# A change to a kernel

A Trainium2 kernel in raw Bass. Each change is traced through the code before it is run; then its result is given, and at the end why.

## The inputs

From the reference program:

~~~python
D_MODEL = 1024
BATCH = 1
SEQ = 512
DEPTH = 2
DEC_BATCH = 8
DEC_SEQ = 1
PAST_LEN = 2048
PAGE_SIZE = 128
N_EVEN = (DEPTH + 1) // 2
N_ODD = DEPTH // 2
HG_HEADS = 4
HG_DK = 128
HG_DV = 128
HG_CHUNK = 64
MLA_HEADS = 4
Q_LORA = 384
KV_LORA = 256
NOPE_DIM = 128
ROPE_DIM = 64
V_DIM = 128
ROPE_THETA = 10000.0
MLA_SCALE = (NOPE_DIM + ROPE_DIM) ** -0.5
Q_BLOCK = 128
CONV_DIM = D_MODEL
CONV_WIDTH = 31
PEER_HEADS = 8
N_KEYS = 128
N_EXPERTS = N_KEYS * N_KEYS
PEER_DK = 256
PEER_HALF = PEER_DK // 2
PEER_TOPK = 16
PEER_BLOCK = 256
DN_ALPHA = (2 * DEPTH) ** 0.25
DN_BETA = (8 * DEPTH) ** -0.25
LN_EPS = 1e-5
RMS_EPS = 1e-6
HG_QK_W = HG_HEADS * HG_DK
HG_V_W = HG_HEADS * HG_DV
MIX_IN_SIZES = (HG_QK_W, HG_QK_W, HG_V_W, HG_V_W, Q_LORA, KV_LORA, ROPE_DIM)
MIX_IN = sum(MIX_IN_SIZES)
SPLIT_POINTS = [int(v) for v in np.cumsum(MIX_IN_SIZES)[:-1]]
MIX_OUT = HG_V_W + MLA_HEADS * V_DIM
kernel_name = 'hybrid_hgrn2_mla_conformer_peer_step'
~~~

The reference program's inputs, by name, type and shape:

~~~text
x_prompt: float32 [1, 512, 1024]
x_sample: float32 [8, 1, 1024]
cache_mla_latent: float32 [1, 160, 128, 256]
cache_mla_krope: float32 [1, 160, 128, 64]
state_hgrn: float32 [1, 8, 4, 128, 128]
state_conv: float32 [1, 8, 30, 1024]
page_table: int32 [8, 16]
hg_lb_logits: float32 [3, 512]
mix_w_in: float32 [1, 1024, 2752]
mla_q_norm: float32 [1, 384]
mla_w_uq: float32 [1, 384, 768]
mla_kv_norm: float32 [1, 256]
mla_w_ukv: float32 [1, 256, 4, 256]
hg_out_norm: float32 [1, 128]
mix_w_out: float32 [1, 1024, 1024]
conv_w_pw1: float32 [1, 1024, 2048]
conv_b_pw1: float32 [1, 2048]
conv_w_dw: float32 [1, 31, 1024]
conv_b_dw: float32 [1, 1024]
conv_ln_g: float32 [1, 1024]
conv_ln_b: float32 [1, 1024]
conv_w_pw2: float32 [1, 1024, 1024]
conv_b_pw2: float32 [1, 1024]
peer_w_q: float32 [2, 1024, 2048]
peer_sub_keys: float32 [2, 2, 8, 128, 128]
peer_u: float32 [2, 16384, 1024]
peer_v: float32 [2, 16384, 1024]
ln_g: float32 [2, 2, 1024]
ln_b: float32 [2, 2, 1024]
~~~

## The kernel

This version passes the check below. Parts that the changes do not touch are left out, as marked.

~~~python
from contextlib import ExitStack
import concourse.bass as bass
import numpy as np
from concourse import mybir
F32 = mybir.dt.float32
F32R = mybir.dt.float32r
U32 = mybir.dt.uint32
I32 = mybir.dt.int32
ALU = mybir.AluOpType
ACT = mybir.ActivationFunctionType
AX = mybir.AxisListType
P = 128
D = 1024
KC = D // P
TP, TS = 512, 8
T = TP + TS
TH = T // 2
TW = (4 * TH + 63) // 64 * 16
TT, NT = 128, 5
NP = NT - 1
# ... lines 21 to 23 left out
QC, CC = QL // P, KVL // P
PAST, PAGE = 2048, 128
NPG = PAST // PAGE
POOL_PAGES = 160
MIX = 4 * H + QC + CC + 1
CW = 31
PH = 8
NK = 128
HP = 2 * PH
TOPK = 16
CANDA, CANDB = 4, 12
NCAND = CANDA * 16 + CANDB * 4
NEG = -3.0e38
ALPHA = 4.0 ** 0.25
SCALE = float(128 + ROPE) ** -0.5
LN_EPS, RMS_EPS = 1e-5, 1e-6
LEVELS = 8
GB = 8
NG = NK // GB
QT = 32
TD = 416
TG = T - TD
NQ = TD // QT
PT = TT // QT
BT = 8
FIND, PLAIN, BATCHES = 16, 4, TT // BT
PER_TILE = PLAIN + BATCHES
# ... lines 51 to 61 stand in the diff
for _name, _n in (("ln_g00", KC), ("ln_g01", KC), ("ln_g10", KC), ("ln_g11", KC),
                  ("ln_b00", KC), ("ln_b01", KC), ("ln_b10", KC), ("ln_b11", KC),
                  ("b_pw1", 2 * KC), ("b_dw", KC), ("cln_g", KC), ("cln_b", KC), ("b_pw2", KC),
                  ("q_norm", QC), ("kv_norm", CC), ("out_norm", 1), ("lb", 3 * H), ("w_dw", CW * KC)):
    VEC[_name] = _at
    _at += _n
NVEC = _at
def bc(ap, axis, n):
    a = ap.unsqueeze(axis)
    shape = list(a.shape)
    shape[axis] = n
    return a.broadcast_to(shape)
def halves(ap):
    return ap.rearrange("p (a t) -> p a t", a=2)
def wait(eng, sem, value):
    eng.wait_ge(sem, value)
    if not isinstance(value, int):
        eng.nop(nofuse=True)
class Chain:
    def __init__(self, eng, sem):
        self.eng, self.sem, self.n = eng, sem, 0
    def __call__(self, ins, base=0):
        self.n += 1
        ins.then_inc(self.sem, 1)
        wait(self.eng, self.sem, base + self.n)
class Stage:
# ... lines 88 to 97 left out
    def sb(self, name, shape, dt=F32, align=None):
        if align and self.nc.sbuf_base % align:
            self.sb(name + "_gap", [P, (align - self.nc.sbuf_base % align) // 4])
        return self.ctx.enter_context(self.nc.sbuf_tensor(f"{self.name}_{name}", shape, dt))
    def sem(self, name):
        self.sems.append(self.nc.alloc_semaphore(name=f"{self.name}_{name}"))
        return self.sems[-1]
# ... lines 105 to 117 left out
def load_constants(nc, a, k, arrive):
    with Stage(nc, "load") as s:
        zeroed = s.sem("zeroed")
        filled = s.sem("filled")
        with s.block() as block:
# ... lines 123 to 130 left out
            def _(v):
                v.memset(k.mean_d[:], 1.0 / D)
# ... lines 133 to 142 left out
def linear(nc, k, name, w, rhs, out, m, kc, residual=False, bias=None, arrive=None):
    with Stage(nc, name) as s:
# ... lines 145 to 147 left out
        rhs_h = s.sb("rhs_h", [P, kc, 2, TW], F32R, align=64)
        rhs_l = s.sb("rhs_l", [P, kc, 2, TW], F32R, align=64)
        landed = [s.sem(f"landed{b}") for b in range(2)]
# ... lines 151 to 157 left out
        with s.block() as block:
            @block.sync
            def _(sp):
                for b in range(2):
                    sp.sem_inc(landed[b], 16)
                with sp.Fori(0, m // 2 - 1) as i:
                    for b in range(2):
                        wait(sp, slab_split, 2 * i + b + 1)
                        sp.dma_start(slab[:, b], w[bass.ds(2 * i + 2 + b, 1)].rearrange("o p k m -> (o p) k m")
                                     ).then_inc(landed[b], 16)
# ... lines 168 to 185 left out
            def _(act):
                def high(i, b):
                    act.wait_ge(landed[b], 16 * i + 16)
                    act.activation(slab_h[:, b], slab[:, b], ACT.Copy).then_inc(slab_high, 1)
# ... lines 190 to 192 left out
                for c in range(kc):
                    if arrive:
                        act.wait_ge(arrive.rows[c], 16)
                    act.activation(rhs_h[:, c, :, 0:TH], halves(rhs[:, c]), ACT.Copy).then_inc(rhs_high, 1)
                if residual:
                    act.activation(out[:], k.x[:], ACT.Copy, scale=ALPHA).then_inc(scaled, 1)
# ... lines 199 to 206 left out
            def _(v):
                def low(i, b):
                    v.wait_ge(slab_high, 2 * i + b + 1)
                    v.tensor_tensor(slab_l[:, b], slab[:, b], slab_h[:, b].bitcast(F32), ALU.subtract
                                    ).then_inc(slab_split, 1)
                def collect(i, b):
                    o = halves(out[:, bass.ds(2 * i + b, 1), :].rearrange("p o t -> p (o t)"))
                    banks = k.ps[:, 2 * b:2 * b + 2, 0:TH]
                    v.wait_ge(summed, 2 * i + b + 1)
                    if bias is not None:
                        at = VEC[bias] + 2 * i + b
                        ins = v.scalar_tensor_tensor(o, banks, k.vec[:, bass.ds(at, 1)], o, ALU.add, ALU.add)
# ... lines 219 to 225 left out
                for c in range(kc):
                    v.wait_ge(rhs_high, c + 1)
                    v.tensor_tensor(rhs_l[:, c, :, 0:TH], halves(rhs[:, c]), rhs_h[:, c, :, 0:TH].bitcast(F32), ALU.subtract).then_inc(rhs_split, 1)
# ... lines 229 to 243 left out
def layer_norm(nc, k, name, r, g, b, out, func, ahead=(), store=None):
    with Stage(nc, name) as s:
# ... lines 246 to 261 left out
        with s.block() as block:
# ... lines 263 to 288 left out
            def _(v):
                chain = Chain(v, link)
                def centre(h):
                    v.wait_ge(mean_ready, h + 1)
                    for c in range(0, KC, 2):
                        rh = r[:, c:c + 2, part[h]]
                        v.tensor_tensor(rh, rh, bc(k.ps[:, h, 0:TH], 1, 2), ALU.subtract).then_inc(centred, 1)
# ... lines 296 to 325 left out
        def sb(name, shape, dt=F32):
            return ctx.enter_context(nc.sbuf_tensor(name, shape, dt))
# ... lines 328 to 333 left out
        self.ring = sb("ring", [P, 2, KC, P])
# ... lines 335 to 338 left out
def recurrence(nc, k, a, proj, cat):
    ON_ACT = 5
    with Stage(nc, "rec") as s:
# ... lines 342 to 358 left out
        landed = s.sem("landed")
# ... lines 360 to 384 left out
        with s.block() as block:
            @block.sync
            def _(sp):
                sp.dma_start(masks[:], a["masks"]).then_inc(landed, 16)
# ... lines 389 to 405 left out
            def _(act):
# ... lines 407 to 411 left out
                for n in range(0, TS, 2):
                    act.wait_ge(v_spread, n + 2)
                    act.activation(spread[:, n:n + 2].rearrange("p n h d -> p n (h d)"), k.ps[:, n:n + 2, :], ACT.Copy
# ... lines 415 to 418 left out
                for n in range(TS):
                    for h in range(H):
                        ins = act.activation(one[:, n, h], one[:, n, h], ACT.Copy, scale=fs[:, h, n:n + 1])
                    ins.then_inc(scaled, 1)
                act.wait_ge(level_read, ON_ACT)
                for level in range(ON_ACT, LEVELS):
# ... lines 425 to 427 left out
                    for b in range(0, CL, 2 * m):
                        rows, cols = slice(b, b + m), slice(b + m, b + 2 * m)
                        new = k.ps[rows, bank:bank + 4, :].rearrange("s h (c t) -> s (h c) t", t=CL)
                        ins = act.activation(attn[rows].rearrange("s h c t -> s (h c) t")[:, :, cols], new[:, :, cols], ACT.Copy)
                    ins.then_inc(act_read, 1)
                act.wait_ge(turned, 2)
                act.activation(kt[:, 2:4].rearrange("s h c d -> s h (c d)"), k.ps[:, 2:4, :], ACT.Copy).then_inc(kt_act, 1)
                for c in range(NCH):
                    act.wait_ge(chunk_ready, c + 1)
                    act.activation(cat[:, 0:H, c * CL:(c + 1) * CL], k.ps[:, 4 + c, :].rearrange("p (h t) -> p h t", h=H), ACT.Copy)
            @block.vector
            def _(v):
# ... lines 440 to 443 left out
                v.tensor_tensor(lb[:, 0:3], logit, bc(lb[:, 3], 1, 3), ALU.subtract).then_inc(lb_m, 1)
# ... lines 445 to 473 left out
                for level in range(1, LEVELS + 1):
# ... lines 475 to 495 left out
                    if level == 1:
                        v.wait_ge(cleared, 1)
                        v.wait_ge(landed, 16)
# ... lines 499 to 673 left out
def latent_queries(nc, k, a, proj, wuq, wuk, qabs, qpe, kpe, ckv, pages, ct0, landed):
    with Stage(nc, "lq") as s:
# ... lines 676 to 689 left out
        with s.block() as block:
            @block.sync
            def _(sp):
# ... lines 693 to 696 left out
                fetch_pages(sp, a, pages, ct0, 0, landed[0])
# ... lines 698 to 756 left out
def fetch_pages(sp, a, pages, ct, n, landed):
    UNR = 4
    with sp.Fori(0, NPG // UNR) as p:
        page = [sp.value_load(pages[0:1, bass.ds(UNR * p + (NPG * n + j), 1)], min_val=0, max_val=POOL_PAGES - 1)
                for j in range(UNR)]
        for j in range(UNR):
            sp.dma_start(ct[:, bass.ds(UNR * p + j, 1)].rearrange("k o f -> k (o f)"),
                         a["cache"][bass.ds(page[j], 1)].rearrange("o k f -> (o k) f")).then_inc(landed, 16)
def attention(nc, k, a, qabs, qpe, kpe, ckv, proj, pages, ct0, landed):
# ... lines 766 to 781 left out
    with Stage(nc, "pa") as s:
# ... lines 783 to 834 left out
        S, PT, R, SC, TR, O = 0, 1, 2, 3, 5, 7
        with s.block() as block:
# ... lines 837 to 843 left out
            def _(sp):
                for n in range(1, TS):
                    if n >= 2:
                        sp.wait_ge(weighed, n - 1)
                    fetch_pages(sp, a, pages, ct[n % 2], n, landed[n % 2])
            @block.tensor
            def _(pe):
# ... lines 851 to 860 left out
                def sample_scores(n):
                    pe.wait_ge(landed[n % 2], 16 * NPG * (n // 2 + 1))
# ... lines 863 to 944 left out
            def _(v):
# ... lines 946 to 1017 left out
                v.tensor_tensor(w8[:, 0:NGR], sm, bc(m8[:], 1, NGR), ALU.subtract)
                v.tensor_tensor(w8[:, NGR], new8[:], m8[:], ALU.subtract).then_inc(w_shifted, 1)
# ... lines 1020 to 1038 left out
            def _(act):
# ... lines 1040 to 1049 left out
                for n in range(TS):
# ... lines 1051 to 1058 left out
                    act.activation(spt, k.ps[:, PT, :], ACT.Copy).then_inc(spt_ready, 1)
# ... lines 1060 to 1064 left out
def latent_values(nc, k, a, olat, cat):
    with Stage(nc, "lv") as s:
        w = s.sb("w", [P, H, CC, P])
        landed = s.sem("landed")
        fetched = s.sem("fetched")
        ready = s.sem("ready")
        with s.block() as block:
            @block.sync
            def _(sp):
                sp.dma_start(w[:], a["w_uv"]).then_inc(landed, 16)
                load_ahead(sp, slabs(k, a["w_mix_out"]), fetched)
            @block.tensor
            def _(pe):
                pe.wait_ge(landed, 16)
# ... lines 1079 to 1089 left out
def mixer(nc, k, a, proj, r, arrive):
    with Stage(nc, "mixer") as s:
# ... lines 1092 to 1094 left out
        with Stage(nc, "mla") as t:
# ... lines 1096 to 1101 left out
            landed = [t.sem(f"landed{b}") for b in range(2)]
            with Stage(nc, "uq") as u:
# ... lines 1104 to 1106 left out
                latent_queries(nc, k, a, proj, wuq, wuk, qabs, qpe, kpe, ckv, pages, ct0, landed)
            olat = proj[:, 0:H * CC].rearrange("p (h c) t -> p h c t", h=H)
            attention(nc, k, a, qabs, qpe, kpe, ckv, proj, pages, ct0, landed)
            latent_values(nc, k, a, olat, cat)
        linear(nc, k, "mix_out", a["w_mix_out"], cat, r, KC, KC, residual=True)
class Overlay:
    def __init__(self, nc, s, name, size):
        self.nc, self.name = nc, f"{s.name}_{name}"
        self.at = (nc.sbuf_base + 63) // 64 * 64
        self.end = self.at + size
        s.sb(name, [P, size // 4 + 16])
    def row(self):
        return Row(self)
class Row:
    def __init__(self, over):
        self.over, self.at = over, over.at
    def sb(self, name, shape, dt=F32):
        n = 4
        for d in shape[1:]:
            n *= d
        t = self.over.nc.alloc_sbuf_tensor_at(f"{self.over.name}_{name}", shape, dt, offset=self.at)
        self.at += (n + 31) // 32 * 32
        assert self.at <= self.over.end, (name, self.at - self.over.end)
        return t
def peer_layer(nc, k, a, layer):
    with Stage(nc, f"peer{layer}") as s:
        over = Overlay(nc, s, "x_then_r", KC * 2 * TW * 4)
        xh = over.row().sb("xh", [P, KC, 2, TW], F32R)
        r = over.row().sb("r", [P, KC, T])
        peer_experts(nc, k, a, layer, xh, r)
        layer_norm(nc, k, f"ln{layer}1", r, f"ln_g{layer}1", f"ln_b{layer}1", k.x, ACT.Identity,
# ... lines 1138 to 1144 stand in the diff
        crest = s.sb("crest", [TT, PH, NCAND])
        best = s.sb("best", [TT, PH, TOPK])
        expd = s.sb("expd", [TT, PH, TOPK])
        pos = s.sb("pos", [TT, PH, TOPK], U32)
        part = s.sb("part", [TT, PH, TOPK], U32)
        shift = s.sb("shift", [TT, 2, PH, TOPK], U32)
        is_b = s.sb("is_b", [TT, PH, TOPK])
        ra = s.sb("ra", [TT, PH, TOPK])
        rb = s.sb("rb", [TT, PH, TOPK])
        pick = s.sb("pick", [TT, PH * TOPK, TOPK])
        ijg = s.sb("ijg", [TT, 3, PH * TOPK])
        total = s.sb("total", [TT, PH])
        cols = s.sb("cols", [P, 3, TT])
        number = s.sb("number", [TT, P])
        token = s.sb("token", [TT, 1])
        pair_of = s.sb("pair_of", [TT, P])
        v_idx = s.sb("v_idx", [TT, P], U32)
        h_idx = s.sb("h_idx", [TT, P], U32)
        gate_of = s.sb("gate_of", [TT, P])
        picked = s.sb("picked", [TT, P])
# ... lines 1165 to 1171 stand in the diff
        ranks = first.sb("ranks", [TT, NT, HP, TOPK])
        rows = over.row().sb("rows", [TT, RING, D])
        over = Overlay(nc, s, "over_a", 16384)
        first = over.row()
        onej = first.sb("onej", [P, 2, BT, NK])
        onei = first.sb("onei", [P, 2, BT, NK])
        then = over.row()
        gated = then.sb("gated", [P, TP])
        ah = then.sb("ah", [P, 2, TP], F32R)
        al = then.sb("al", [P, 2, TP], F32R)
        over = Overlay(nc, s, "over_b", 33280)
        first = over.row()
        slab_h = first.sb("slab_h", [P, 2, KC, P], F32R)
        slab_l = first.sb("slab_l", [P, 2, KC, P], F32R)
        keys = first.sb("keys", [P, HP, NK])
        q = first.sb("q", [P, 2, NT * TT])
        rest = first.sb("rest", [TT, NT, NK])
        top = first.sb("top", [TT, NT, TOPK])
        topi = first.sb("topi", [TT, NT, TOPK], U32)
        then = over.row()
        g = then.sb("g", [P, 2, NK, QT])
        gg = g[:].rearrange("p a (q i) t -> p a q (i t)", q=NK // GB).rearrange("p a q (i t) -> p a q i t", i=GB)
        y_turn = k.ps[:, 4:6, :].rearrange("p b (c t) -> p b c t", c=4)
        slab = k.ring
        wq = a["peer_wq"][layer]
        hidden_of = [k.ps[:, 2 * b:2 * b + 2, 0:TH] for b in range(2)]
        q_of = k.ps[:, 4:6, 0:TH]
        score = (k.ps[0:TT, 6:8, :].rearrange("t a n -> t (a n)")[:, 0:NT * NK].rearrange("t (n m) -> t n m", m=NK))
        chunks = (4, 5, 6, 7, 0, 1, 2, 3)
        gates_of = (a["gates"].rearrange("g n j i t -> (g n j i t)")[0:NG * NK * GB * TD]
                    .rearrange("(g j q i t) -> g j q i t", g=NG, q=NQ, j=NK, i=GB))
        turn = k.ps[:, 6, 0:3 * TT].rearrange("p (c t) -> p c t", c=3)
        iota16 = k.iota[0:TT, 0:TOPK]
        keys_landed = s.sem("keys_landed")
        slab_landed = [s.sem(f"slab_landed{b}") for b in range(2)]
        slab_high = s.sem("slab_high")
        slab_split = s.sem("slab_split")
        x_high = s.sem("x_high")
        x_split = s.sem("x_split")
        summed = s.sem("summed")
        q_cleared = s.sem("q_cleared")
# ... lines 1213 to 1219 stand in the diff
        gelu_ready = s.sem("gelu_ready")
        hid_stored = [s.sem(f"hid_stored{b}") for b in range(4)]
        link = s.sem("link")
        elink = s.sem("elink")
        centred = s.sem("centred")
        exped = s.sem("exped")
        ijg_ready = s.sem("ijg_ready")
        turned = s.sem("turned")
        cols_ready = s.sem("cols_ready")
        cols_copied = s.sem("cols_copied")
        one_made = s.sem("one_made")
        one_ready = s.sem("one_ready")
        g_ready = s.sem("g_ready")
        g_free = s.sem("g_free")
        g_stored = [s.sem(f"g_stored{b}") for b in range(2)]
        idx_ready = s.sem("idx_ready")
        idx_made = s.sem("idx_made")
        rows_landed = [s.sem(f"rows_landed{b}") for b in range(RING)]
        picked_landed = [s.sem(f"picked_landed{b}") for b in range(2)]
        weight_made = s.sem("weight_made")
        pick_done = s.sem("pick_done")
        y_turned = s.sem("y_turned")
        bank_read = s.sem("bank_read")
        g_landed = [s.sem(f"g_landed{b}") for b in range(2)]
        hid_landed = [s.sem(f"hid_landed{b}") for b in range(4)]
        gated_ready = s.sem("gated_ready")
        a_high = s.sem("a_high")
        a_ready = s.sem("a_ready")
        chunk_done = s.sem("chunk_done")
        with s.block() as block:
# ... lines 1250 to 1262 stand in the diff
                                 ).then_inc(hid_stored[b % 4], 16)
                def store_gates(piece, par, c):
                    n = NG // 4
                    if c == 0:
                        wait(sp, g_free, 2 * PT * piece + 2 * PT + 2)
                    sp.dma_start(gates_of[n * c:n * c + n, :, bass.ds(piece, 1)].rearrange("g j o i t -> j g (o i t)"),
                                 g[:, par, n * GB * c:n * GB * (c + 1)].rearrange("j (g i) t -> j g (i t)", i=GB)
                                 ).then_inc(g_stored[par], 16)
                def load_gates(grp, par, c):
                    q0, q1 = SHARES[c]
                    sp.dma_start(gg[:, par, q0:q1].rearrange("j q i t -> j (q i t)"),
                                 gates_of[bass.ds(grp, 1), :, q0:q1].rearrange("o j q i t -> (o j) (q i t)")
                                 ).then_inc(g_landed[par], 16)
                def load_hid(m, b):
                    if isinstance(m, int) and m < 4:
                        sp.wait_ge(hid_stored[b % 4], 16 * (NK // 4) + 16)
                    else:
                        wait(sp, gated_ready, m - 3)
                    sp.dma_start(act[:, b % 4, 0:TD], a["hidden"][bass.ds(m, 1), :, 0:TD].rearrange("o p t -> (o p) t")
                                 ).then_inc(hid_landed[b % 4], 16)
                for b in range(2):
# ... lines 1284 to 1291 stand in the diff
                    if slabs_left:
                        wait(sp, slab_split, n + 1)
                        sp.dma_start(slab[:, b % 2], wq[bass.ds(n + 2, 1)].rearrange("o p k m -> (o p) k m")
                                     ).then_inc(slab_landed[b % 2], 16)
                    load(n + LOAD, b + LOAD)
                    store(n, b)
                with sp.Fori(0, HP // 4 - 1) as i:
                    for b in range(4):
                        find(i, b)
                for b in range(4):
                    find(HP // 4 - 1, b, b < 2)
                def plain(n, b):
                    load(n + LOAD, b + LOAD)
                    store(n, b)
                with sp.Fori(FIND // 4, ONES // 4) as i:
                    for b in range(4):
                        plain(4 * i + b, b)
                for b in range(4):
                    plain(ONES + b, b)
                def tile(t, batches):
                    first = ONES + PER_TILE * t + PLAIN
                    pieces = batches // PT
                    for v in range(pieces):
                        for b in range(PT):
                            plain(first + PT * v + b, b)
                            if v:
                                store_gates(PT * t + v - 1, (v - 1) % 2, b)
# ... lines 1319 to 1324 left out
                for n in range(TAIL + PLAIN, NK):
                    if n + LOAD < NK:
                        load(n + LOAD, n + LOAD)
                    else:
                        load_v(n + LOAD - NK, n + LOAD)
# ... lines 1330 to 1338 left out
                def out(grp, par, b, last=False):
# ... lines 1340 to 1342 left out
                    if not last or b + LOAD < GB:
                        load_v(m + LOAD, b + LOAD)
                def refill(grp, par, c):
                    wait(sp, gated_ready, GB * (grp + 1))
# ... lines 1347 to 1360 left out
                    if b < 4:
                        refill(NG - 3, 1, b)
                    out(NG - 2, 0, b)
                for b in range(GB):
                    out(NG - 1, 1, b, True)
            @block.gpsimd
            def _(pool):
                def fetch_hidden(n):
                    pool.indirect_dma_start(
                        out=picked[0:TG, n:n + 1], out_offset=None, in_=a["hidden"].rearrange("n e (t o) -> (n e t) o", o=1),
                        in_offset=bass.IndirectOffsetOnAxis(ap=h_idx[0:TG, n:n + 1], axis=0),
                    ).then_inc(picked_landed[n // 8 % 2], 16)
                def fetch_row(n):
                    pool.indirect_dma_start(
                        out=rows[0:TG, n % RING], out_offset=None, in_=a["peer_v"].rearrange("i e d -> (i e) d"),
                        in_offset=bass.IndirectOffsetOnAxis(ap=v_idx[0:TG, n:n + 1], axis=0),
                    ).then_inc(rows_landed[n % RING], 16)
                pool.wait_ge(idx_ready, 1)
                for b in range(4):
                    pool.wait_ge(hid_stored[b], 16 * (NK // 4) + 16)
                for n in range(8):
                    fetch_hidden(n)
                pool.wait_ge(block_done, NK)
                for n in range(RING):
                    fetch_row(n)
                for n in range(8, 16):
# ... lines 1387 to 1393 stand in the diff
                    pool.wait_ge(rows_landed[b], 16 * P // RING)
                for b in range(2):
                    pool.wait_ge(picked_landed[b], 16 * P // 2)
            @block.tensor
            def _(pe):
                def project(s, b, first=False):
                    pe.wait_ge(slab_split, s + 1)
                    pe.wait_ge(q_copied, s + 1)
                    for h in range(2):
                        for c in range(KC):
                            if first and h == 0:
                                pe.wait_ge(x_split, c + 1)
                            pe.matmul(q_of[:, h], slab_l[:, b % 2, c], xh[:, c, h, 0:TH], start=(c == 0), stop=False)
                            pe.matmul(q_of[:, h], slab_h[:, b % 2, c], xl[:, c, h, 0:TH], start=False, stop=False)
                            mm = pe.matmul(q_of[:, h], slab_h[:, b % 2, c], xh[:, c, h, 0:TH], start=False, stop=(c == KC - 1))
                    mm.then_inc(summed, 1)
                def scores(s, b):
                    pe.wait_ge(q_copied, s + 2)
                    pe.wait_ge(score_free, s + 1)
                    for t in range(NT):
                        mm = pe.matmul(score[:, t], q[:, b % 2, STARTS[t]:STARTS[t] + TT],
                                       keys[:, bass.ds(s, 1), :].rearrange("p o n -> p (o n)"), start=True, stop=True)
                    mm.then_inc(score_ready, 1)
                def hidden(n, b):
                    pe.wait_ge(split_done, n + 1)
                    pe.wait_ge(gelu_ready, n + 1)
                    for h in range(2):
                        o = hidden_of[b % 2][:, h]
                        for c in range(KC):
                            pe.matmul(o, ul[:, b % 4, c], xh[:, c, h, 0:TH], start=(c == 0), stop=False)
                            pe.matmul(o, uh[:, b % 4, c], xl[:, c, h, 0:TH], start=False, stop=False)
                            mm = pe.matmul(o, uh[:, b % 4, c], xh[:, c, h, 0:TH], start=False, stop=(c == KC - 1))
# ... lines 1426 to 1443 left out
                with pe.Fori(0, HP // 4 - 1) as i:
# ... lines 1445 to 1448 left out
                for b in range(HP - 4, HP):
                    if b + 1 < HP:
# ... lines 1451 to 1471 left out
                def out(m, b, first=False, last=False):
                    pe.wait_ge(split_done, NK + m + 1)
                    pe.wait_ge(a_ready, m + 1)
                    for c in chunks:
                        if first and c in (0, 2):
                            pe.wait_ge(gelu_ready, NK + 1 + c // 2)
                        o = k.ps[:, c, 0:TD]
                        pe.matmul(o, ul[:, b % 4, c], ah[:, b % 2, 0:TD], start=first, stop=False)
                        pe.matmul(o, uh[:, b % 4, c], al[:, b % 2, 0:TD], start=False, stop=False)
                        mm = pe.matmul(o, uh[:, b % 4, c], ah[:, b % 2, 0:TD], start=False, stop=last)
                        if last:
                            mm.then_inc(chunk_done, 1)
                    if not last:
                        mm.then_inc(block_done, 1)
                pe.wait_ge(g_free, 2 * ((NP - 1) * BATCHES + LAST) + 2)
                for m in range(4):
                    out(m, m, m == 0)
                with pe.Fori(1, NK // 4 - 1) as i:
                    for b in range(4):
                        out(4 * i + b, b)
                for m in range(NK - 4, NK):
                    out(m, m, False, m == NK - 1)
                pe.wait_ge(pick_done, P)
                pe.wait_ge(bank_read, 2)
                for c in range(KC):
                    mm = pe.transpose(y_turn[:, c // 4, c % 4, 0:TG], acc[0:TG, c * P:(c + 1) * P], k.ident[0:TG, 0:TG])
                mm.then_inc(y_turned, 1)
            @block.scalar
            def _(act_e):
                def slab_top(s, b):
                    act_e.wait_ge(slab_landed[b % 2], 8 * (s - b % 2) + 16)
                    if not isinstance(s, int) or s >= 2:
# ... lines 1504 to 1513 stand in the diff
                    act_e.activation(halves(act[:, b % 4]), hidden_of[b % 2], ACT.Gelu).then_inc(gelu_ready, 1)
                def copy_q(s, b):
                    act_e.wait_ge(summed, s + 1)
                    act_e.wait_ge(score_ready, s + 1)
                    act_e.activation(halves(q[:, b % 2, 0:T]), q_of, ACT.Copy).then_inc(q_copied, 1)
                def copy_gates(n, b, v):
                    for m in range(2):
                        act_e.wait_ge(g_ready, 2 * n + m + 5)
                        at = BT * (b % PT) + 4 * m
                        act_e.activation(g[:, v % 2, :, at:at + 4], k.ps[:, 4 + m, :].rearrange("j (t i) -> j i t", t=4), ACT.Copy
                                         ).then_inc(g_free, 1)
                act_e.sem_inc(q_copied, 1)
                act_e.sem_inc(score_ready, 2)
                act_e.sem_inc(gelu_ready, 2)
                act_e.sem_inc(g_free, 2)
                for b in range(4):
                    act_e.sem_inc(hid_stored[b], 16)
                for b in range(2):
                    act_e.sem_inc(g_stored[b], 64)
                slab_top(0, 0)
                for c in range(KC):
                    act_e.activation(xh[:, c, :, 0:TH], halves(k.x[:, c]), ACT.Copy).then_inc(x_high, 1)
                slab_top(1, 1)
                for n in range(LOW):
                    high(n, n)
                copy_q(0, 0)
# ... lines 1540 to 1547 left out
                with act_e.Fori(0, HP // 4 - 1) as i:
                    for b in range(4):
                        find(i, b)
                for b in range(4):
                    find(HP // 4 - 1, b, True)
                def exponentials(n):
                    act_e.wait_ge(centred, n + 1)
                    act_e.activation(expd[:], expd[:], ACT.Exp).then_inc(exped, 1)
# ... lines 1556 to 1565 left out
                def tile(t, last=False):
                    first = ONES + PER_TILE * t
                    for b in range(PLAIN):
                        plain(first + b, b)
                    for v in range((LAST if last else BATCHES) // 4):
                        for b in range(4):
                            if b == 0:
                                act_e.wait_ge(g_stored[v % 2], 64 * (2 * t + v // 2) + 64)
                            copy_gates(BATCHES * t + 4 * v + b, b, v)
                            plain(first + PLAIN + 4 * v + b, b)
                        if v == 1 and not last:
                            exponentials(t + 2)
                with act_e.Fori(0, NP - 1) as t:
                    tile(t)
                tile(NP - 1, True)
                for n in range(TAIL, NK):
                    high(n + LOW, n + LOW)
                    gelu(n, n)
                for m in range(4):
                    high(NK + m + LOW, m + LOW)
                with act_e.Fori(1, NK // 4 - 1) as i:
                    for b in range(4):
                        high(NK + 4 * i + b + LOW, b + LOW)
                high(2 * NK - 1, 3)
            @block.vector
            def _(v):
                def slab_low(s, b):
                    v.wait_ge(slab_high, s + 1)
                    v.tensor_tensor(slab_l[:, b % 2], slab[:, b % 2], slab_h[:, b % 2].bitcast(F32), ALU.subtract
# ... lines 1595 to 1601 stand in the diff
                for c in range(KC):
                    v.wait_ge(x_high, c + 1)
                    v.tensor_tensor(xl[:, c, :, 0:TH], halves(k.x[:, c]), xh[:, c, :, 0:TH].bitcast(F32), ALU.subtract).then_inc(x_split, 1)
                slab_low(1, 1)
                for n in range(LOW):
                    low(n, n)
                def search(i, b, chain, base):
                    s = 4 * i + b
                    sc = score
                    wait(v, score_ready, s + 3)
                    for t in range(NT):
                        ins = v.max(top[:, t, 0:8], sc[:, t])
                    chain(ins, base)
                    for t in range(NT):
                        v.max_index(topi[:, t, 0:8], top[:, t, 0:8], sc[:, t])
                        ins = v.match_replace(rest[:, t], top[:, t, 0:8], sc[:, t], NEG)
                        if t == NT - 1:
                            ins.then_inc(score_free, 1)
                    wait(v, score_free, s + 2)
                    for t in range(NT):
                        ins = v.max(top[:, t, 8:16], rest[:, t])
                    chain(ins, base)
                    for t in range(NT):
                        ins = v.max_index(topi[:, t, 8:16], top[:, t, 8:16], rest[:, t])
                    n = bass.ds(s, 1)
                    v.tensor_copy(values[:, :, n, :].rearrange("t n o r -> t n (o r)"), top[:])
# ... lines 1628 to 1637 left out
                with v.Fori(0, HP // 4 - 1) as i:
                    find(i)
                find(HP // 4 - 1, True)
                def select(piece, n, t, chain, base):
                    tile = bass.ds(t, 1)
# ... lines 1643 to 1645 left out
                    def equal(r):
                        chain(v.tensor_tensor(pick[:], bc(r[:].rearrange("t h r -> t (h r)"), 2, TOPK),
                                              bc(iota16, 1, PH * TOPK), ALU.is_equal), base)
                    def weigh(p):
                        chain(v.tensor_tensor(wide, wide, bc(rank[:, :, p, :], 2, TOPK), ALU.mult), base)
# ... lines 1651 to 1667 left out
                    elif piece == 4:
# ... lines 1669 to 1671 left out
                        v.tensor_tensor(expd[:], best[:], bc(best[:, :, 0], 2, TOPK), ALU.subtract).then_inc(centred, 1)
                    elif piece == 5:
# ... lines 1674 to 1677 left out
                        v.tensor_tensor(ra[:], shift[:, 1], shift[:, 0], ALU.subtract)
                        chain(v.tensor_single_scalar(pos[:], pos[:], 15, ALU.bitwise_and), base)
                        v.tensor_scalar(ra[:], ra[:], -12.0, None, ALU.add)
                        chain(v.tensor_tensor(rb[:], part[:], pos[:], ALU.subtract), base)
# ... lines 1682 to 1696 left out
                    elif piece == 12:
# ... lines 1698 to 1701 left out
                        v.tensor_tensor(ijg[:, 2].rearrange("t (h r) -> t h r", h=PH), expd[:], bc(total[:], 2, TOPK),
# ... lines 1703 to 1719 left out
                v.tensor_scalar(v_idx[:], pair_of[:], float(layer * NK * P), None, ALU.add)
# ... lines 1721 to 1725 left out
                def one_hot(n, at, b):
# ... lines 1727 to 1731 left out
                    wait(v, one_made, n + 1)
                    v.tensor_tensor(onei[:, b % 2], onei[:, b % 2], bc(cols[:, 2, tok], 2, NK), ALU.mult).then_inc(one_ready, 1)
                PIECES = {0: 0, 1: 1, 2: 2, 4: 3, 5: 4, 7: 5, 9: 6, 10: 7, 12: 8, 13: 9, 15: 10, 16: 11, 19: 12}
                def tile(t, last=False):
                    chain = Chain(v, elink)
                    first = ONES + PER_TILE * t
                    for b in range(PLAIN + LAST if last else PER_TILE):
                        if b < PLAIN:
                            low(first + b + LOW, b + LOW)
                        if b == PLAIN - 1:
                            v.wait_ge(turned, t + 1)
                            v.tensor_copy(cols[:], turn).then_inc(cols_copied, 1)
                            wait(v, cols_copied, t + 1)
# ... lines 1745 to 1750 left out
                            select(PIECES[b], t + 2, t + 1, chain, STEPS * (t + 2))
                    assert last or chain.n == STEPS
                with v.Fori(0, NP - 1) as t:
                    tile(t)
                tile(NP - 1, True)
                def product(m, b, par):
                    if isinstance(m, int):
                        v.wait_ge(g_landed[par], 64 * (m // (2 * GB)) + 64)
                    else:
                        v.wait_ge(g_landed[par], 4 * (m - GB * par - b) + 64)
                    v.wait_ge(hid_landed[b % 4], 4 * (m - b % 4) + 16)
                    if not isinstance(m, int) or m:
                        wait(v, a_ready, m)
                    v.tensor_tensor(gated[:, 0:TD].rearrange("p (q t) -> p q t", q=NQ),
                                    act[:, b % 4, 0:TD].rearrange("p (q t) -> p q t", q=NQ),
                                    gg[:, par, 0:NQ, b], ALU.mult).then_inc(gated_ready, 1)
                def split(m, b):
                    v.wait_ge(block_done, NK + m - 1)
                    wait(v, gated_ready, m + 1)
                    v.tensor_copy(ah[:, b % 2, 0:TD], gated[:, 0:TD]).then_inc(a_high, 1)
                    wait(v, a_high, m + 1)
                    v.tensor_tensor(al[:, b % 2, 0:TD], gated[:, 0:TD], ah[:, b % 2, 0:TD].bitcast(F32), ALU.subtract
                                    ).then_inc(a_ready, 1)
                def add_pick(n, b):
                    if b % 8 == 0:
                        v.wait_ge(picked_landed[b // 8 % 2], 128 * (n // 16) + 128 if isinstance(n, int) else 8 * (n - b) + 128)
# ... lines 1777 to 1783 stand in the diff
                    else:
                        w = weight[0:TG, bass.ds(n, 1)]
                    if isinstance(n, int) and n == 0:
                        v.tensor_scalar(acc[0:TG], row, w, None, ALU.mult).then_inc(pick_done, 1)
                    else:
                        wait(v, pick_done, n)
                        v.scalar_tensor_tensor(acc[0:TG], row, w, acc[0:TG], ALU.mult, ALU.add).then_inc(pick_done, 1)
                for n in range(TAIL, NK):
                    low(n + LOW, n + LOW)
                def pair(i):
                    for par in range(2):
                        for b in range(GB):
                            m = 2 * GB * i + GB * par + b
                            split(m, b)
                            if not isinstance(m, int) or 0 < m < NK + 1 - LOW:
                                low(NK + m + LOW - 1, b + LOW - 1)
                            if not isinstance(m, int) or m >= LAG:
                                add_pick(m - LAG, (GB * par + b - LAG) % 16)
                            if not isinstance(m, int) or m + 1 < NK:
                                product(m + 1, (b + 1) % GB, (GB * par + b + 1) // GB % 2)
                product(0, 0, 0)
                pair(0)
                with v.Fori(1, NG // 2 - 1) as i:
                    pair(i)
                pair(NG // 2 - 1)
                for n in range(P - LAG, P):
# ... lines 1810 to 1818 left out
def conv_module(nc, k, a, h, r):
    LEFT = CW - 1
    ON_PE = 4
    with Stage(nc, "conv") as s:
        y = s.sb("y", [P, KC, T])
        with Stage(nc, "convin") as t:
# ... lines 1825 to 1831 left out
            landed = t.sem("landed")
# ... lines 1833 to 1840 left out
            with t.block() as block:
                @block.sync
                def _(sp):
                    sp.dma_start(old[:], a["state_conv"]).then_inc(landed, 16)
# ... lines 1845 to 1849 left out
                def _(pe):
                    def tap(j, b, last=False):
                        for c in range(ON_PE):
                            pe.wait_ge(diag_ready, ON_PE * j + c + 1)
                            first = isinstance(j, int) and j == 0
                            if first:
                                pe.wait_ge(glu, c + 1)
                            pe.matmul(k.ps[:, c, :], diag[:, b, c], ext[:, c, bass.ds(j, TP)], start=first, stop=last
# ... lines 1858 to 1865 left out
                def _(act):
                    def diagonals(j, b):
                        for c in range(ON_PE):
                            if not isinstance(j, int) or j > 1:
                                act.wait_ge(diag_used, ON_PE * (j - 2) + c + 1)
                            act.activation(diag[:, b, c], k.ident[:], ACT.Copy,
                                           scale=k.vec[:, bass.ds(j + (VEC["w_dw"] + c * CW), 1)]).then_inc(diag_ready, 1)
# ... lines 1873 to 1885 left out
                def _(v):
# ... lines 1887 to 1895 left out
                    v.wait_ge(landed, 16)
# ... lines 1897 to 1908 left out
                    with v.Fori(1, CW) as j:
                        for c in mine:
                            o = y[:, c, 0:TP]
                            v.wait_ge(done, (KC - ON_PE) * (j - 1) + c - ON_PE + 1)
                            v.scalar_tensor_tensor(o, ext[:, c, bass.ds(j, TP)],
                                                   k.vec[:, bass.ds(j + (VEC["w_dw"] + c * CW), 1)], o, ALU.mult, ALU.add
# ... lines 1915 to 1918 left out
def build(nc, a):
    with ExitStack() as ctx:
        k = Kept(nc, ctx)
        for layer in range(2):
            with Stage(nc, f"layer{layer}") as s:
                wide = s.sb("wide", [P, MIX, T])
                r = wide[:, 0:KC]
                if layer == 0:
# ... lines 1927 to 1931 left out
                layer_norm(nc, k, f"ln{layer}0", r, f"ln_g{layer}0", f"ln_b{layer}0", k.x, ACT.Identity,
                           slabs(k, a["peer_wq"][layer]))
            peer_layer(nc, k, a, layer)
_OUTS = {"y": (P, KC, T), "new_lat": (P, CC, T), "new_kpe": (ROPE, T), "new_hgrn_p": (P, H, P),
         "new_hgrn_s": (TS, P, H, P), "new_conv_p": (P, KC, CW - 1), "new_conv_s": (P, KC, TS, CW - 1)}
_SCRATCH = {"gates": (NG, NT, NK, GB, TT), "hidden": (AHEAD, P, T)}
# ... lines 1938 to 1942 left out
def _layout(i):
    swap = np.r_[ROPE // 2:ROPE, 0:ROPE // 2]
    x = np.concatenate([i["x_prompt"].reshape(TP, D), i["x_sample"].reshape(TS, D)])
# ... lines 1946 to 1968 left out
    return {
# ... lines 1970 to 1986 left out
        "peer_keys": i["peer_sub_keys"].transpose(0, 4, 2, 1, 3).reshape(2, P, HP, NK),
        "peer_u": i["peer_u"].reshape(2 * NK, P, KC, P).transpose(0, 3, 2, 1),
        "peer_v": i["peer_v"].reshape(2 * NK, P, D),
    }
def kernel(**inputs):
# ... lines 1992 to 2005 left out
    out = (prompt[0][None], sample[0], prompt[1][None, None], prompt[2][None, None],
           o["new_hgrn_p"].transpose(1, 0, 2)[None, None],
           o["new_conv_p"].transpose(2, 1, 0).reshape(1, 1, CW - 1, D),
           sample[1][None], sample[2][None], o["new_hgrn_s"].transpose(0, 2, 1, 3)[None],
           o["new_conv_s"].transpose(2, 3, 1, 0).reshape(1, TS, CW - 1, D))
    return tuple(np.ascontiguousarray(z) for z in out)
~~~

## The check

Each version is built for the chip and then run in the instruction-level simulator with its race detector on. The run must end, and the outputs must be finite and agree with the reference within bounds. A version can fail by a data race, a semaphore race, a deadlock, NaN or inf, wrong values, a read of memory that it has not written, or a refusal by the build. The simulator fills memory that was never written with NaN and refuses most reads of bytes that still belong to an earlier tile.

## Change 1, to the kernel above

~~~diff
--- before.py
+++ after.py
@@ -51,11 +51,11 @@
 ONES = FIND + 2 * BT
 LAST = (TD - (NP - 1) * TT) // BT
 TAIL = ONES + (NP - 1) * PER_TILE + PLAIN + LAST
-RING, LAG = 8, 4
+RING, LAG = 4, 4
 STARTS = tuple(t * TT for t in range(NP)) + (TD,)
 SHARES = tuple((NQ * c // 4, NQ * (c + 1) // 4) for c in range(4))
 LOW = 3
-LOAD = 5
+LOAD = 7
 AHEAD = NK
 VEC = {}
 _at = 0
@@ -1138,7 +1138,7 @@
                    slabs(k, a["w_pw1"]) if layer == 0 else (), a["y"] if layer else None)
 def peer_experts(nc, k, a, layer, xh, r):
     with Stage(nc, f"experts{layer}") as s:
-        u = s.sb("u", [P, 2, KC, P])
+        u = s.sb("u", [P, 4, KC, P])
         uh = s.sb("uh", [P, 4, KC, P], F32R)
         ul = s.sb("ul", [P, 4, KC, P], F32R)
         cand = s.sb("cand", [TT, PH, NCAND])
@@ -1165,7 +1165,7 @@
         weight = s.sb("weight", [TT, P])
         acc = s.sb("acc", [TT, D])
         act = s.sb("act", [P, 4, T])
-        over = Overlay(nc, s, "over_x", 4 * RING * D)
+        over = Overlay(nc, s, "over_x", 4 * KC * 2 * TW + 8 * NT * HP * TOPK)
         first = over.row()
         xl = first.sb("xl", [P, KC, 2, TW], F32R)
         values = first.sb("values", [TT, NT, HP, TOPK])
@@ -1213,7 +1213,7 @@
         q_copied = s.sem("q_copied")
         score_free = s.sem("score_free")
         score_ready = s.sem("score_ready")
-        landed = [s.sem(f"landed{b}") for b in range(2)]
+        landed = [s.sem(f"landed{b}") for b in range(4)]
         high_done = s.sem("high_done")
         split_done = s.sem("split_done")
         block_done = s.sem("block_done")
@@ -1250,13 +1250,13 @@
             @block.sync
             def _(sp):
                 def load(n, b):
-                    wait(sp, split_done, n - 1)
-                    sp.dma_start(u[:, b % 2], a["peer_u"][bass.ds(layer * NK + n, 1)]
-                                 .rearrange("o p k e -> (o p) k e")).then_inc(landed[b % 2], 16)
+                    wait(sp, split_done, n - 3)
+                    sp.dma_start(u[:, b % 4], a["peer_u"][bass.ds(layer * NK + n, 1)]
+                                 .rearrange("o p k e -> (o p) k e")).then_inc(landed[b % 4], 16)
                 def load_v(m, b):
-                    wait(sp, split_done, NK + m - 1)
-                    sp.dma_start(u[:, b % 2].rearrange("p k e -> p (k e)"), a["peer_v"][bass.ds(layer * NK + m, 1)]
-                                 .rearrange("o e d -> (o e) d")).then_inc(landed[b % 2], 16)
+                    wait(sp, split_done, NK + m - 3)
+                    sp.dma_start(u[:, b % 4].rearrange("p k e -> p (k e)"), a["peer_v"][bass.ds(layer * NK + m, 1)]
+                                 .rearrange("o e d -> (o e) d")).then_inc(landed[b % 4], 16)
                 def store(n, b):
                     wait(sp, gelu_ready, n + 3)
                     sp.dma_start(a["hidden"][bass.ds(n, 1)].rearrange("o p t -> (o p) t"), act[:, b % 4]
@@ -1284,8 +1284,9 @@
                     sp.sem_inc(slab_landed[b], 16)
                 sp.dma_start(u[:, 0], a["peer_u"][layer * NK]).then_inc(landed[0], 16)
                 sp.dma_start(keys[:], a["peer_keys"][layer]).then_inc(keys_landed, 16)
-                sp.dma_start(u[:, 1], a["peer_u"][layer * NK + 1]).then_inc(landed[1], 16)
-                for n in range(2, LOAD):
+                for n in range(1, 4):
+                    sp.dma_start(u[:, n], a["peer_u"][layer * NK + n]).then_inc(landed[n], 16)
+                for n in range(4, LOAD):
                     load(n, n)
                 def find(i, b, slabs_left=True):
                     n = 4 * i + b
@@ -1387,7 +1388,7 @@
                     fetch_hidden(n)
                 for n in range(RING, P):
                     pool.wait_ge(pick_done, n - RING + 1)
-                    if n + 8 < P:
+                    if 16 <= n + 8 < P:
                         fetch_hidden(n + 8)
                     fetch_row(n)
                 for b in range(RING):
@@ -1504,10 +1505,10 @@
                         act_e.wait_ge(summed, s - 1)
                     act_e.activation(slab_h[:, b % 2], slab[:, b % 2], ACT.Copy).then_inc(slab_high, 1)
                 def high(n, b, behind_gelu=False):
-                    act_e.wait_ge(landed[b % 2], 8 * (n - b % 2) + 16)
+                    act_e.wait_ge(landed[b % 4], 4 * (n - b % 4) + 16)
                     if not behind_gelu and (not isinstance(n, int) or n >= 4):
                         act_e.wait_ge(block_done, n - 3)
-                    act_e.activation(uh[:, b % 4], u[:, b % 2], ACT.Copy).then_inc(high_done, 1)
+                    act_e.activation(uh[:, b % 4], u[:, b % 4], ACT.Copy).then_inc(high_done, 1)
                 def gelu(n, b):
                     act_e.wait_ge(block_done, n + 1)
                     act_e.wait_ge(hid_stored[b % 4], 4 * (n - b % 4) + 16)
@@ -1595,7 +1596,7 @@
                                     ).then_inc(slab_split, 1)
                 def low(n, b):
                     v.wait_ge(high_done, n + 1)
-                    v.tensor_tensor(ul[:, b % 4], u[:, b % 2], uh[:, b % 4].bitcast(F32), ALU.subtract).then_inc(split_done, 1)
+                    v.tensor_tensor(ul[:, b % 4], u[:, b % 4], uh[:, b % 4].bitcast(F32), ALU.subtract).then_inc(split_done, 1)
                 v.memset(q[:, :, T:NT * TT], 0.0).then_inc(q_cleared, 1)
                 v.sem_inc(score_free, 1)
                 slab_low(0, 0)
@@ -1777,7 +1778,7 @@
                         w = slice(n, n + 8) if isinstance(n, int) else bass.ds(n, 8)
                         v.tensor_tensor(weight[0:TG, w], picked[0:TG, w], gate_of[0:TG, w], ALU.mult).then_inc(weight_made, 8)
                         wait(v, weight_made, n + 8)
-                    v.wait_ge(rows_landed[b % RING], 16 * (n // RING) + 16 if isinstance(n, int) else 2 * (n - b % RING) + 16)
+                    v.wait_ge(rows_landed[b % RING], 16 * (n // RING) + 16 if isinstance(n, int) else 16 // RING * (n - b % RING) + 16)
                     row = rows[0:TG, b % RING]
                     if isinstance(n, int):
                         w = weight[0:TG, n:n + 1]
~~~

### Trace

1. The diff, hunk by hunk.
- Constants: `RING` 8 to 4 (`rows` slots, `rows_landed`), `LOAD` 5 to 7 (prefetch distance of `load`/`load_v`).
- `u` goes from `[P, 2, KC, P]` to `[P, 4, KC, P]`.
- `over_x` size goes from `4 * RING * D` to `4 * KC * 2 * TW + 8 * NT * HP * TOPK`.
- `landed` goes from 2 to 4 semaphores.
- `load`/`load_v`: slot `b % 4`, wait `n - 3` or `NK + m - 3` on `split_done`.
- Prologue: four direct loads, then `load(n, n)` for 4 to 6.
- Pool: guard `16 <= n + 8 < P` on `fetch_hidden`.
- `high`, `low`: slot `b % 4`, new `landed` threshold.
- `add_pick`: dynamic `rows_landed` threshold uses `16 // RING`.

2. Overlay bytes. TH = 260, so TW = (1040+63)//64*16 = 272. `xl` takes 8*2*272*4 = 17408. `values` and `ranks` take 5*16*16*4 = 5120 each. The total is 27648. The new size is 17408 + 8*5*16*16 = 27648. `assert self.at <= self.over.end` holds with equality, since 17408 and 5120 are multiples of 32. `rows` now needs 4*1024*4 = 16384, which fits and lies wholly over `xl`.

3. Space. `u` grows 8192 and `over_x` shrinks 5120, a net of +3072. Could it overflow?
- x_then_r 17472; u, uh, ul 49152; running 66624.
- cand, crest 7168; best, expd, pos, part 2048; shift 1024; is_b, ra, rb 1536; pick 8192; ijg 1536; total 32; cols 1536; running 89696.
- number, pair_of, v_idx, h_idx, gate_of, picked 3072; token at most 32; weight 512; acc 4096; act 8320; running 105728.
- over_x 27712, over_a 16448, over_b 33344; total 183232.

The Trainium skill's SBUF page gives about 208 KiB usable, leaving about 29,600 bytes for the kept tensors. Of those, `k.x` is 16640 and `ring` 8192. `vec` has 64+48+18+248 = 378 columns, or 1512 bytes. If `ident`, `mean_d` and `iota` are 512 each, the sum is 27880, leaving about 1,700 spare. The remaining kept tensors stand in left-out lines, so the total cannot be closed. `wide` is not live, because `peer_layer` stands outside that `with`. No printed line shows an overflow; this stays a residual risk.

4. Reuse of `u`. `load(n)` overwrites slot n%4, last used by block n-4. `split_done` counts `low` in order, so `split_done >= n - 3` means `low(n-4)` has completed. That `low` waited `high_done >= n-3`, so ScalarE's read of the slot has completed too.
- First trips: `load(4)` waits 1, after `low(0)`; `load(6)` waits 3, after `low(2)`. `low(0..2)` come from `for n in range(LOW)`, so no block still to be loaded is needed.
- Middle: n = 50 issues `load(57)`, waiting 54, after `low(53)`, whose slot is 1 = 57%4.
- `load_v(6)` is block 134 and waits 131, after `low(130)`, slot 2 on both sides.

5. Do the slot arguments agree with the block numbers? ONES = 32, PER_TILE = 20, PLAIN = 4 and PT = 4, so every tile's `first` is 0 mod 4, and TAIL = 32+60+4+4 = 100. `load(n + LOAD, b + LOAD)` therefore keeps b congruent to n mod 4. NK = 128 and GB = 8 preserve it for `load_v`. In `pair`, `low(NK + m + LOW - 1, b + LOW - 1)` gives m+2 against b+2. The last `high(2 * NK - 1, 3)` matches 255%4 = 3.

6. `landed` thresholds: block n is load number n//4+1 on its semaphore, so full completion is 16*(n//4)+16 = 4*(n - n%4)+16, the code's expression. Checks: n = 3 gives 16, n = 57 gives 240 (15 loads), n = 255 gives 1024 (64 loads). Could two transfers on one semaphore be in flight, which the Trainium skill's DMA page warns mixes partial counts? `load(n)` follows `low(n-4)`, and that block's `high` waited for the full count. Only one is open per semaphore.

7. Could the deeper prefetch make SP stall earlier than before? At trip n the wait is n+7-3 = n+4; the old one was n+5-1 = n+4. The same holds for `load_v`: NK+m+4 both times. Stores and gate transfers thus sit behind identical thresholds. The prologue waits of 1, 2, 3 are also the old ones.

8. Coverage at the ends. In the last static loop, n = 120 issues `load(127)`, n = 121 issues `load_v(0)`, and n = 127 issues `load_v(6)`. `out` at m = 0 issues `load_v(7)`. `out(NG - 2, 0, 7)` is m = 119 and issues 126. In the last group `b + LOAD < GB` admits only b = 0, m = 120, which issues 127. No block is missed or repeated, and no DRAM index leaves its range, on the printed lines. Lines 1319 to 1324 and 1330 to 1338 are left out.

9. `rows` ring. `fetch_row(n)` for n >= 4 waits `pick_done >= n - 3`, so `add_pick(n-4)` has finished reading slot n%4. The wait in `add_pick` is static 16*(n//4)+16, dynamic 4*(n - b%4)+16. With n = m-4 and b = n mod 16 they agree: n = 12 gives 64 (4 fetches), n = 61 gives 256 (16 fetches). The final pool wait is 16*128//4 = 512, 32 fetches per slot. One fetch per semaphore is in flight, since `add_pick(n-4)` saw the full count.

10. When does `rows` first overwrite `xl`? `pool.wait_ge(block_done, NK)` stands before the first `fetch_row`, and the readers of `xl` are the projection and hidden matmuls, which precede or make up those 128 blocks in TensorE order. The PSUM page states matmuls complete in program order. `values` and `ranks` now lie outside `rows`.

11. `fetch_hidden`. 0 to 7, then 8 to 15 are issued up front. The loop now starts at n = 4; n = 4..7 would have repeated 12 to 15, and the guard excludes them. n = 8 issues 16, n = 119 issues 127: each column once, 64 per semaphore, matching 16*128//2 = 1024. Group 2 reuses `picked_landed[0]`; its first issue waits `pick_done >= 5`, after `add_pick(0)` passed 128. Group 3's first, at n = 16, waits 13, after `add_pick(8)`. `add_pick(16)` needs columns 16 to 23, the last issued at n = 15 after `pick_done >= 12`. No cycle arises.

12. Could a shorter ring deadlock VectorE against Pool? `add_pick(n)` needs `fetch_row(n)`, which needs only `add_pick(n-4)`, earlier in VectorE order. With RING = 4 the pool simply follows the picks.

13. Forecast. Every slot, threshold and wait moves consistently. The riskiest new access is the DMA into `u[:, b % 4]`, closed by `wait(sp, split_done, n - 3)`. The chief remaining doubt is SBUF space, with a margin of perhaps under 2 KiB that the printed lines cannot settle; a fault there would be a build refusal. A pass is expected.

Verdict before the run: it passes the check (chance of passing: 86 in 100).

### Result

The version passed the check. It also gave the right result on a Trainium2 chip.

## Why change 1 passed

A near version failed with a data race:

~~~text
RaceCondition: Single-core race (core 0)
WRITE(experts0_picked) without proper synchronization with prior op WRITE(experts0_picked) that updates experts0_picked_landed1 to 80, but this WRITE only waited on experts0_picked_landed1 >= 0. Both are SDMA packets (numbered per (queue, engine) ring, over the whole run, in the order their producers registered them): prior is packets on SWDGE queue 0 (qPoolDynamic) engines 0,1,2,3,4,5,6,7,8,9,10,11,12 (#16 on engine 0); current is packets on SWDGE queue 0 (qPoolDynamic) engines 0,4,5,6,7,8,9,10,11,12,13,14,15 (#20 on engine 0): the two DMAs spray these bytes over their engines differently (or [cut]
[cut]
~~~

From that version to this one:

~~~diff
--- before.py
+++ after.py
@@ -1389,5 +1389,5 @@
                 for n in range(RING, P):
                     pool.wait_ge(pick_done, n - RING + 1)
-                    if n + 8 < P:
+                    if 16 <= n + 8 < P:
                         fetch_hidden(n + 8)
                     fetch_row(n)
@@ -1779,5 +1779,5 @@
                         v.tensor_tensor(weight[0:TG, w], picked[0:TG, w], gate_of[0:TG, w], ALU.mult).then_inc(weight_made, 8)
                         wait(v, weight_made, n + 8)
-                    v.wait_ge(rows_landed[b % RING], 16 * (n // RING) + 16 if isinstance(n, int) else 2 * (n - b % RING) + 16)
+                    v.wait_ge(rows_landed[b % RING], 16 * (n // RING) + 16 if isinstance(n, int) else 16 // RING * (n - b % RING) + 16)
                     row = rows[0:TG, b % RING]
                     if isinstance(n, int):
~~~

The easiest place to break was Pool's refetch loop, `for n in range(RING, P)`. With `RING` at 8 it began at n = 8, so `fetch_hidden(n + 8)` began at column 16; that protected the kernel before the change. With `RING` at 4 it begins at n = 4, while `for n in range(8, 16)` has already fetched columns 8 to 15. `if 16 <= n + 8 < P` skips n = 4 to 7, so each column is fetched once and each `picked_landed` ends at 64 * 16 = 1024.

The near version had `if n + 8 < P`. Its message fits: on `picked_landed1`, columns 8 to 12 give 16, 32, 48, 64, 80, so the prior write is column 12. The current write covers the same bytes, and the only other fetch of column 12 is the one issued at n = 4. Its wait, `pick_done` >= 1, follows `add_pick(0)`, which waits only on `picked_landed[0]` among the two, hence `>= 0` on the other.

The rule comes from the message and the Trainium skill's DMA page: one queue does not order two DMA writes of the same bytes; a wait for the first's completion before the second's issue does, and here there was none. The repeats would also add 4 * 16 = 64 to that semaphore, so a later 128-step wait could pass early (not run). The repair's other line mends a separate fault that the message does not report: with `RING` at 4 the old factor 2 asks for 2 * 12 + 16 = 40 at the first dynamic n = 12, where four fetches make 64, so that wait could also pass early.

The trace in hindsight. The forecast was right. Step 11 decided it: "n = 4..7 would have repeated 12 to 15, and the guard excludes them", which is exactly the near version's fault.

Step 12 is false: `fetch_row(n)` "needs only `add_pick(n-4)`". Pool's queue also stands behind `idx_ready`, `hid_stored` and `pool.wait_ge(block_done, NK)`; no printed line makes those depend on a pick, so the absence of a cycle stands.

Step 10 rested on the left-out lines that increment `block_done` for the hidden blocks; step 8 on left-out loop lines, as it said. Step 3's open doubt is settled: the build found the space. The other counts recompute.

To carry over. When a ring depth also sets where a refill loop starts, list the indices issued before the loop and those of its first trips; any index issued twice is an unordered DMA write unless its second issue is held until the first one has completed.
